# Simpler attention unit order and score banks, plus a rearranged tail of the residual, second-norm and router pipeline across PE, ACT, DVE, Pool and SP

A Trainium2 kernel in raw Bass, reviewed for correctness before it was run.

## The reference

~~~python
import jax, jax.numpy as jnp
from jax import lax
import numpy as np
D_MODEL = 1024
BATCH = 1
SEQ = 1024
DEPTH = 1
CHUNK = 64
Q_BLOCK = 128
HEAD_DIM = 64
N_HEADS_A = 8
N_HEADS_B = 8
IDX_HEADS = 8
IDX_DIM = 64
TOPK_MAX = 256
ROPE_DIM = HEAD_DIM // 4
ROPE_THETA = 500000.0
N_GROUPS = 4
EXPERTS_PER_GROUP = 8
N_EXPERTS = N_GROUPS * EXPERTS_PER_GROUP
TOPK_IN_GROUP = 2
D_EXPERT = 512
EXPERT_BLOCK = 128
RMS_EPS = 1e-6
NEG_INF = -1e30
ATTN_SCALE = HEAD_DIM ** -0.5
IDX_SCALE = IDX_DIM ** -0.5
W_IN_SPLITS = (N_HEADS_A * HEAD_DIM, HEAD_DIM, HEAD_DIM, IDX_HEADS * IDX_DIM, IDX_DIM, IDX_HEADS,
               N_HEADS_B * HEAD_DIM, N_HEADS_B * HEAD_DIM, N_HEADS_B * HEAD_DIM, N_HEADS_B,
               D_MODEL, D_MODEL)
W_IN_COLS = sum(W_IN_SPLITS)
kernel_name = 'hybrid_dsa_fox_hiermoe_adaln_block'
def _split_cols(proj):
    offs = []
    acc = 0
    for w in W_IN_SPLITS[:-1]:
        acc += w
        offs.append(acc)
    return jnp.split(proj, offs, axis=-1)
def rmsnorm(t, g):
    tf = t.astype(jnp.float32)
    tf = tf * lax.rsqrt(jnp.mean(tf * tf, axis=-1, keepdims=True) + RMS_EPS)
    return (tf * g.astype(jnp.float32)).astype(t.dtype)
def modulate(h, shift, scale):
    return h * (1.0 + scale[:, None, :]) + shift[:, None, :]
def rope_tables(positions):
    inv_freq = ROPE_THETA ** (-jnp.arange(0, ROPE_DIM, 2, dtype=jnp.float32) / ROPE_DIM)
    ang = positions.astype(jnp.float32)[..., None] * inv_freq
    return jnp.cos(ang), jnp.sin(ang)
def partial_rope(t, cos, sin):
    extra = t.ndim - 3
    cos = cos.reshape(cos.shape[:2] + (1,) * extra + cos.shape[2:])
    sin = sin.reshape(sin.shape[:2] + (1,) * extra + sin.shape[2:])
    half = ROPE_DIM // 2
    r = t[..., :ROPE_DIM].astype(jnp.float32)
    r1, r2 = r[..., :half], r[..., half:]
    rot = jnp.concatenate([r1 * cos - r2 * sin, r2 * cos + r1 * sin], axis=-1)
    return jnp.concatenate([rot.astype(t.dtype), t[..., ROPE_DIM:]], axis=-1)
def token_mixers(h, cos, sin, w_in, b_forget, w_out_a, w_out_b, w_out):
    B, S, _ = h.shape
    nb = S // Q_BLOCK
    topk = min(TOPK_MAX, S // 4)
    qa, ka, va, qi, ki, wi, qb, kb, vb, fb, ga, gb = _split_cols(h @ w_in)
    qa = partial_rope(qa.reshape(B, S, N_HEADS_A, HEAD_DIM), cos, sin)
    ka = partial_rope(ka, cos, sin)
    qi = partial_rope(qi.reshape(B, S, IDX_HEADS, IDX_DIM), cos, sin)
    ki = partial_rope(ki, cos, sin)
    wi = wi * IDX_HEADS ** -0.5
    chunk_id = jnp.arange(S) // CHUNK
    def blocks(t):
        return jnp.swapaxes(t.reshape((B, nb, Q_BLOCK) + t.shape[2:]), 0, 1)
    def unblock(t):
        return jnp.swapaxes(t, 0, 1).reshape((B, S) + t.shape[3:])
    def dsa_block(args):
        bi, q_blk, qi_blk, wi_blk = args
        q_chunk = (bi * Q_BLOCK + jnp.arange(Q_BLOCK)) // CHUNK
        rel = jnp.einsum('bqhd,bsd->bqhs', qi_blk, ki,
                         preferred_element_type=jnp.float32) * IDX_SCALE
        score = jnp.einsum('bqh,bqhs->bqs', wi_blk.astype(jnp.float32), jax.nn.relu(rel))
        admissible = chunk_id[None, :] <= q_chunk[:, None]
        score = jnp.where(admissible[None], score, NEG_INF)
        _, sel = lax.top_k(score, topk)
        valid = chunk_id[sel] <= q_chunk[None, :, None]
        k_sel = jax.vmap(lambda t, i: t[i])(ka, sel)
        v_sel = jax.vmap(lambda t, i: t[i])(va, sel)
        logit = jnp.einsum('bqhd,bqkd->bqhk', q_blk, k_sel,
                           preferred_element_type=jnp.float32) * ATTN_SCALE
        logit = jnp.where(valid[:, :, None, :], logit, NEG_INF)
        p = jax.nn.softmax(logit, axis=-1).astype(v_sel.dtype)
        return jnp.einsum('bqhk,bqkd->bqhd', p, v_sel)
    oa = unblock(lax.map(dsa_block, (jnp.arange(nb), blocks(qa), blocks(qi), blocks(wi))))
    qb = qb.reshape(B, S, N_HEADS_B, HEAD_DIM)
    kb = kb.reshape(B, S, N_HEADS_B, HEAD_DIM)
    vb = vb.reshape(B, S, N_HEADS_B, HEAD_DIM)
    logf = jax.nn.log_sigmoid(fb.astype(jnp.float32) + b_forget.astype(jnp.float32))
    cum = jnp.cumsum(logf, axis=1)
    cum_t = jnp.swapaxes(cum, 1, 2)
    key_pos = jnp.arange(S)
    def fox_block(args):
        bi, q_blk, cq_blk = args
        q_pos = bi * Q_BLOCK + jnp.arange(Q_BLOCK)
        logit = jnp.einsum('bqhd,bshd->bhqs', q_blk, kb,
                           preferred_element_type=jnp.float32) * ATTN_SCALE
        logit = logit + jnp.swapaxes(cq_blk, 1, 2)[..., None] - cum_t[:, :, None, :]
        causal = key_pos[None, :] <= q_pos[:, None]
        logit = jnp.where(causal[None, None], logit, NEG_INF)
        p = jax.nn.softmax(logit, axis=-1).astype(vb.dtype)
        return jnp.einsum('bhqs,bshd->bqhd', p, vb)
    ob = unblock(lax.map(fox_block, (jnp.arange(nb), blocks(qb), blocks(cum))))
    ya = oa.reshape(B, S, N_HEADS_A * HEAD_DIM) @ w_out_a
    yb = ob.reshape(B, S, N_HEADS_B * HEAD_DIM) @ w_out_b
    merged = jax.nn.sigmoid(ga) * ya + jax.nn.sigmoid(gb) * yb
    return merged @ w_out
def hier_moe(h, w_group, b_group, w_router, b_router, w_e_gate, w_e_up, w_e_down):
    B, S, D = h.shape
    xt = h.reshape(B * S, D)
    N = xt.shape[0]
    g_logits = (xt @ w_group).astype(jnp.float32) + b_group.astype(jnp.float32)
    g_prob = jax.nn.softmax(g_logits, axis=-1)
    grp = jnp.argmax(g_logits, axis=-1)
    p_grp = jnp.take_along_axis(g_prob, grp[:, None], axis=1)[:, 0]
    e_logits = ((xt @ w_router).astype(jnp.float32) + b_router.astype(jnp.float32))
    e_logits = e_logits.reshape(N, N_GROUPS, EXPERTS_PER_GROUP)
    e_in = jnp.take_along_axis(e_logits, grp[:, None, None], axis=1)[:, 0]
    top_v, top_i = lax.top_k(e_in, TOPK_IN_GROUP)
    gate_w = jax.nn.softmax(top_v, axis=-1) * p_grp[:, None]
    eid = grp[:, None] * EXPERTS_PER_GROUP + top_i
    A = N * TOPK_IN_GROUP
    flat_e = eid.reshape(-1)
    flat_tok = jnp.repeat(jnp.arange(N, dtype=jnp.int32), TOPK_IN_GROUP)
    flat_w = gate_w.reshape(-1)
    order = jnp.argsort(flat_e)
    se, stok, sw = flat_e[order], flat_tok[order], flat_w[order]
    counts = jnp.bincount(flat_e, length=N_EXPERTS)
    start = jnp.cumsum(counts) - counts
    padded = (counts + EXPERT_BLOCK - 1) // EXPERT_BLOCK * EXPERT_BLOCK
    pend = jnp.cumsum(padded)
    pstart = pend - padded
    dest = pstart[se] + (jnp.arange(A) - start[se])
    P = (A + EXPERT_BLOCK - 1) // EXPERT_BLOCK * EXPERT_BLOCK + N_EXPERTS * EXPERT_BLOCK
    n_blocks = P // EXPERT_BLOCK
    tok_buf = jnp.zeros((P,), jnp.int32).at[dest].set(stok)
    w_buf = jnp.zeros((P,), jnp.float32).at[dest].set(sw)
    block_e = jnp.minimum(jnp.searchsorted(pend, jnp.arange(n_blocks) * EXPERT_BLOCK, side='right'),
                          N_EXPERTS - 1)
    def expert_block(args):
        e, toks = args
        xb = xt[toks]
        hid = jax.nn.silu(xb @ w_e_gate[e]) * (xb @ w_e_up[e])
        return hid @ w_e_down[e]
    y_buf = lax.map(expert_block, (block_e, tok_buf.reshape(n_blocks, EXPERT_BLOCK)))
    contrib = (y_buf.reshape(P, D) * w_buf[:, None]).astype(xt.dtype)
    y = jnp.zeros_like(xt).at[tok_buf].add(contrib)
    return y.reshape(B, S, D)
def setup_inputs(seed: int = 0) -> dict:
    key = jax.random.key(seed)
    ks = jax.random.split(key, 24)
    L, D = DEPTH, D_MODEL
    def nrm(k, shape, scale):
        return jax.random.normal(k, shape, jnp.float32) * scale
    x = nrm(ks[0], (BATCH, SEQ, D), 1.0)
    c = nrm(ks[1], (BATCH, D), 1.0)
    start = jax.random.randint(ks[2], (BATCH, 1), 0, 64, dtype=jnp.int32) * CHUNK
    positions = (start + jnp.arange(SEQ, dtype=jnp.int32)[None, :]).astype(jnp.int32)
    return {
        'x': x,
        'c': c,
        'positions': positions,
        'w_mod': nrm(ks[3], (L, D, 6 * D), D ** -0.5),
        'b_mod': nrm(ks[4], (L, 6 * D), 0.02),
        'g_mix': 1.0 + nrm(ks[5], (L, D), 0.02),
        'w_in': nrm(ks[6], (L, D, W_IN_COLS), D ** -0.5),
        'b_forget': 2.0 + nrm(ks[7], (L, N_HEADS_B), 0.5),
        'w_out_a': nrm(ks[8], (L, N_HEADS_A * HEAD_DIM, D), (N_HEADS_A * HEAD_DIM) ** -0.5),
        'w_out_b': nrm(ks[9], (L, N_HEADS_B * HEAD_DIM, D), (N_HEADS_B * HEAD_DIM) ** -0.5),
        'w_out': nrm(ks[10], (L, D, D), D ** -0.5),
        'g_ffn': 1.0 + nrm(ks[11], (L, D), 0.02),
        'w_group': nrm(ks[12], (L, D, N_GROUPS), D ** -0.5),
        'b_group': nrm(ks[13], (L, N_GROUPS), 0.01),
        'w_router': nrm(ks[14], (L, D, N_EXPERTS), D ** -0.5),
        'b_router': nrm(ks[15], (L, N_EXPERTS), 0.01),
        'w_e_gate': nrm(ks[16], (L, N_EXPERTS, D, D_EXPERT), D ** -0.5),
        'w_e_up': nrm(ks[17], (L, N_EXPERTS, D, D_EXPERT), D ** -0.5),
        'w_e_down': nrm(ks[18], (L, N_EXPERTS, D_EXPERT, D), D_EXPERT ** -0.5),
        'g_final': 1.0 + nrm(ks[19], (D,), 0.02),
    }
def reference(x, c, positions, w_mod, b_mod, g_mix, w_in, b_forget, w_out_a, w_out_b, w_out,
              g_ffn, w_group, b_group, w_router, b_router, w_e_gate, w_e_up, w_e_down, g_final):
    cos, sin = rope_tables(positions)
    c_act = jax.nn.silu(c)
    for l in range(DEPTH):
        mod = c_act @ w_mod[l] + b_mod[l]
        sh1, sc1, gt1, sh2, sc2, gt2 = jnp.split(mod, 6, axis=-1)
        h = modulate(rmsnorm(x, g_mix[l]), sh1, sc1)
        x = x + gt1[:, None, :] * token_mixers(h, cos, sin, w_in[l], b_forget[l],
                                               w_out_a[l], w_out_b[l], w_out[l])
        h = modulate(rmsnorm(x, g_ffn[l]), sh2, sc2)
        x = x + gt2[:, None, :] * hier_moe(h, w_group[l], b_group[l], w_router[l], b_router[l],
                                           w_e_gate[l], w_e_up[l], w_e_down[l])
    return rmsnorm(x, g_final)
_drawn_inputs = setup_inputs
def setup_inputs(seed=0):
    import zlib
    import numpy as np
    out = dict(_drawn_inputs(seed))
    spreads = {}
    factors = {'b_group': 6.754, 'b_router': 4.293, 'g_final': 2.839}
    for name, (base, spread) in spreads.items():
        noise = np.random.default_rng([zlib.crc32(name.encode()), seed]).standard_normal(out[name].shape)
        drawn = base * np.exp(spread * noise) if base else spread * noise
        out[name] = __import__('jax').numpy.asarray(drawn.astype(out[name].dtype))
    for name, factor in factors.items():
        out[name] = (out[name] * factor).astype(out[name].dtype)
    return out
~~~

## The kernel before

This version passed the check below.

Parts that the change does not touch are left out, as marked.

~~~python
from contextlib import ExitStack
import numpy as np
import concourse.bass as bass
from concourse import mybir
F32 = mybir.dt.float32
F32R = mybir.dt.float32r
BF16 = mybir.dt.bfloat16
F16 = mybir.dt.float16
I32 = mybir.dt.int32
ALU = mybir.AluOpType
ACT = mybir.ActivationFunctionType
AX = mybir.AxisListType
ds = bass.ds
P = 128
D = 1024
S = 1024
KT = D // P
TT = S // P
HD = 64
NH = 8
PAIRS = NH // 2
ROPE = HD // 4
HALF = ROPE // 2
THETA = 500000.0
CHUNK = 64
TOPK = 256
NG, EPG = 4, 8
NE = NG * EPG
FE = 512
NSEL = 2
NT = 2
TB = P // NT
DQ = D // NT
FQ = FE // NT
NX = DQ // P
NH_T = FQ // P
AHEAD = 2 * NT
SETS = 3
BLOCKS = (S * NSEL // TB + NE + AHEAD - 1) // AHEAD * AHEAD
RUN = S // TB
MORE = 5
ROWS = BLOCKS + AHEAD
ORDER = [g * EPG + e for e in range(EPG) for g in range(NG)]
EPS = 1e-6
NEG = -1e30
U = 1024
C_QA, C_KA, C_VA, C_QI, C_KI, C_WI = 0, 512, 576, 640, 1152, 1216
C_QB, C_KB, C_VB, C_F, C_GA, C_GB = 1224, 1736, 2248, 2760, 2768, 3792
P_KI, P_WI, P_F, P_KA, P_VA, P_N = 0, 64, 72, 80, 144, 208
W_KA, W_QI, W_KI, W_F, W_N = 0, 128, 640, 712, 720
B0 = TOPK // P
NSB = TT - B0
WB = [(b + 1) * P for b in range(TT)]
MOFF = [P * b * (b + 1) // 2 for b in range(TT)]
MTOT = P * TT * (TT + 1) // 2
UNITS = [("b", p, b) for p in range(PAIRS) for b in range(TT - 1, -1, -1)]
UNITS += [("a", p, b) for p in range(PAIRS) for k in range(TT // 2) for b in (TT - 1 - k, k)]
N_B, N_U = PAIRS * TT, 2 * PAIRS * TT
LEAD = 3
SCORE_PAIRS = (TT - TOPK // P) * NH // 2
CHUNKS = [(k, a) for k in range(SCORE_PAIRS) for a in range(0, (TOPK // P + 2 * k // NH + 1) * P, 512)]
LAST_CHUNK = {k: c for c, (k, a) in enumerate(CHUNKS)}
CHUNK_BANKS = ((0, 2), (1, 3), (4, 5))
PIECE_AFTER = (4, 8, 14, 20, 25, 30, 34, 37)
BITS = 31
N_G = NT * KT
O_ORDER = [(1, 0), (1, 1), (1, 2), (1, 3), (0, 0), (0, 1), (0, 2), (0, 3)]
SPLIT_AT = {N_B + 14 + j: j for j in range(6)}
SPLIT_AT[N_U - TT + 3] = 6
A2_AT = N_B + TT + 4
SPLIT_DONE = KT
Y_GROUPS = {0: ((0, 0), (1, 0), (0, 1), (1, 1)), 1: ((2, 0),), 2: ((2, 1),)}
Y_GROUPS.update({t: ((t, 0), (t, 1)) for t in range(3, TT)})
Y_ORDER = [y for t in range(TT) for y in Y_GROUPS[t]]
WOUT_DONE = [2 * SPLIT_DONE + KT, 2 * SPLIT_DONE + 2 * KT + 4]
M_DONE = [WOUT_DONE[0] + 2, WOUT_DONE[0] + 4] + [WOUT_DONE[1] + 2 * (t - 1) for t in range(2, TT)]
GATE_SLOTS, QA_SLOTS, QK_SLOTS, V_SLOTS = range(1, KT), range(KT, KT + 2), range(KT + 2, KT + 6), range(KT + 6, KT + 8)
SLOTS = KT + 8
SLOT_COLS = [(C_GA + m * P, C_GB + m * P) for m in range(KT)]
# ... lines 80 to 82 left out
N_GATES = 4 + 2 * (KT - 1)
QA_BANKS = (6, 7, 4, 5, 0, 1, 2, 3)
MOD_ROWS = {(1, 0): (0, 1), (1, 1): (2, 3), (2, 0): (4, 5), (6, 0): (6, 7)}
CUM_AT, CUM_TURNED_AT = 2, 4
PT = 8
def key_groups(n):
    b = UNITS[n][2]
    return [range(k, min(k + 2, b + 1)) for k in range(0, b + 1, 2)]
GROUP_AT = [0]
for _n in range(N_U):
    GROUP_AT.append(GROUP_AT[-1] + len(key_groups(_n)))
SCORE_SET = [0]
for _n in range(1, N_U):
    SCORE_SET.append(1 - SCORE_SET[-1] if max(UNITS[_n][2], UNITS[_n - 1][2]) < 4 else 0)
def turn_bank(k):
    return (7, 4, 5)[k % 3]
class Tally:
    def __init__(self, sem):
        self.sem, self.n, self.i, self.per, self.n0 = sem, 0, None, 0, 0
    def up(self, ins, by=1):
        ins.then_inc(self.sem, by)
        self.n += by
        return self.now()
    def now(self):
        return self.n if self.i is None else self.i * self.per + self.n
    def enter(self, i, per):
# ... lines 109 to 113 left out
def build(nc, x, c, positions, w_mod, b_mod, g_mix, w_in, b_forget, w_out_a, w_out_b, w_out, g_ffn,
# ... lines 115 to 118 left out
    h2_d = nc.dram_tensor("h2_rows", (S, D), F32).ap()
    y_d = nc.dram_tensor("sum_rows", (S + P, D), F32).ap()
    h2_q = h2_d.rearrange("s (q d) -> (s q) d", q=NT)
    y_q = y_d.rearrange("s (q d) -> (s q) d", q=NT)
    cum_d = nc.dram_tensor("cum_rows", (NH, S), F32).ap()
    gate_d = nc.dram_tensor("gate_rows", (2 * KT, P, S), F32).ap()
    mod_d = nc.dram_tensor("mod_rows", (4, D), F32).ap()
    with ExitStack() as ctx:
        def sb(name, shape, dt=F32):
            return ctx.enter_context(nc.sbuf_tensor(name, shape, dt))
        def sem(name):
            return ctx.enter_context(nc.semaphore(name))
# ... lines 131 to 134 left out
        with nc.sbuf_tensor("arena", [P, 51 * U], F32) as arena:
            pass
        with ExitStack() as spans:
            quads = [spans.enter_context(nc.sbuf_tensor(f"rounded_quad{u}", [P, 4 * U], F32R)) for u in range(0, 48, 4)]
        with ExitStack() as spans:
            spans.enter_context(nc.sbuf_tensor("first_unit", [P, U], F32))
            pairs = [spans.enter_context(nc.sbuf_tensor(f"rounded_pair{u}", [P, 2 * U], F32R)) for u in range(1, 51, 2)]
        with ExitStack() as spans:
            plain_quads = [spans.enter_context(nc.sbuf_tensor(f"plain_quad{u}", [P, 4 * U], F32)) for u in (0, 4)]
        with ExitStack() as spans:
            spans.enter_context(nc.sbuf_tensor("first_units", [P, U], F32))
            plain_pairs = [spans.enter_context(nc.sbuf_tensor(f"plain_pair{u}", [P, 2 * U], F32)) for u in range(1, 51, 2)]
# ... lines 147 to 162 left out
        ps = ctx.enter_context(nc.psum_tensor("ps", [P, 8, 512], F32))
# ... lines 164 to 443 left out
        N_IU = NSB * NH
        block = ctx.enter_context(nc.Block())
        @block.sync
        def _(sp):
# ... lines 448 to 517 left out
            for p in range(1, PAIRS - 1):
                sp.wait_ge(lg_done, 2 * TT * p)
                bias_rows(p + 1)
            sp.wait_ge(pv_done, GROUP_AT[N_B])
# ... lines 522 to 524 left out
            for j, row in enumerate((mod_d[1:2, :], mod_d[2:3, :], g_ffn[0:1, :])):
                sp.dma_start(cols_m[:, j, :], row.rearrange("o (t p) -> p (o t)", p=P), allow_slow_non_contiguous=True).then_inc(mod_out, 16)
            def weights_o(u):
                m, z = u % KT, u % 4
# ... lines 529 to 541 left out
            for z in range(2):
                sp.wait_ge(gate_out[z], 16 * KT)
            sp.wait_ge(lg_done, 2 * N_U)
            for u in range(4):
                if u >= 1:
# ... lines 547 to 557 left out
            for t in range(TT):
                if t == 4:
                    sp.wait_ge(mg_done, 2 + N_G)
                sp.dma_start(x1[t], x_v[t]).then_inc(x_in[t], 16)
            sp.dma_start(wgr[:, :, 0:NG], w_group[0].rearrange("(t q) n -> q t n", q=P), allow_slow_non_contiguous=True).then_inc(r_in, 16)
            sp.dma_start(wgr[:, :, NG:NG + NE], w_router[0].rearrange("(t q) n -> q t n", q=P), allow_slow_non_contiguous=True).then_inc(r_in, 16)
            sp.dma_start(bgr[:, 0:NG], b_group[0:1, :].to_broadcast([P, NG])).then_inc(r_in, 16)
            sp.dma_start(bgr[:, NG:NG + NE], b_router[0:1, :].to_broadcast([P, NE])).then_inc(r_in, 16)
# ... lines 566 to 570 left out
            def weights_dn(c, e):
                sp.dma_start(w_dn[c].rearrange("p (q t) n -> p q t n", q=NT),
                             w_e_down[0, ORDER[e]:ORDER[e] + 1].rearrange("o (q p t) n -> p (o q) t n", q=NT, p=P)).then_inc(wdn_in[c], 16)
            weights_gu(0, 0, ((0, 1), (1, 0)))
            sp.wait_ge(y_ps, 4)
            weights_gu(0, 0, ((0, 0),))
            for t in range(TT):
                sp.wait_ge(x1_ok, 2 * t + 2)
                sp.dma_start(y_d[t * P:(t + 1) * P, :], x1[t]).then_inc(x1_out, 16)
                sp.wait_ge(h2_ok, 2 * t + 2)
                sp.dma_start(h2_d[t * P:(t + 1) * P, :], h2[t % 2]).then_inc(h2_out[t % 2], 16)
            sp.wait_ge(x1_ok, 2 * TT)
            sp.dma_start(gfin, g_final.rearrange("(o n) -> o n", o=1).to_broadcast([P, D])).then_inc(gf_in, 16)
            sp.wait_ge(y_ps, 2 * TT)
            weights_gu(0, 0, ((1, 1),))
            sp.wait_ge(x1_out, 16 * TT)
            sp.wait_ge(ssq_ok, 2 * TT)
            sp.wait_ge(h2t_ps, 2 * TT)
            sp.wait_ge(ms_ok, 2 * TT)
# ... lines 590 to 612 left out
        def _(pool):
            chain = Tally(pool_chain)
            def link(ins):
                pool.wait_ge(pool_chain, chain.up(ins))
            for j in range(HALF):
                pool.memset(invf[:, j:j + 1], float(np.float32(THETA) ** np.float32(-2 * j / ROPE))).then_inc(freq_ok, 1)
            for b in range(NSB):
                pool.memset(wm[:, b:b + 1], float(WB[B0 + b] - TOPK + 1)).then_inc(freq_ok, 1)
            pool.memset(ident[:], 0.0).then_inc(pool_chain, 1)
            pool.memset(upper[:], 1.0).then_inc(pool_chain, 1)
            pool.memset(ones[:], 1.0).then_inc(consts, 1)
            chain.n = 2
            pool.wait_ge(pool_chain, 2)
            pool.affine_select(out=ident[:], in_=ident[:], compare_op=ALU.not_equal, fill=1.0, base=0,
                               pattern=[[-1, P]], channel_multiplier=1).then_inc(consts, 1)
# ... lines 628 to 634 left out
            for t in range(TT):
# ... lines 636 to 643 left out
                chain.up(pool.tensor_scalar(wi[:, t, :], kraw[t % 2][:, P_WI:P_WI + NH], float(np.float32(NH ** -0.5)), None, ALU.mult))
                pool.wait_ge(pool_chain, chain.now())
                pool.tensor_tensor(fall[:, t, :], kraw[t % 2][:, P_F:P_F + NH], bfb, ALU.add).then_inc(k_spread, 1)
            pool.wait_ge(ip_ps, TT)
# ... lines 648 to 650 left out
            for n in range(N_B):
                _, p, b = UNITS[n]
                if n % TT == 0:
                    pool.wait_ge(row_in[p % 2], 32 * (p // 2 + 1))
                else:
                    pool.wait_ge(lg_done, 2 * n)
                for z in range(2):
                    diagonal = bias[p % 2][z][:, b * P:(b + 1) * P]
                    pool.affine_select(out=diagonal, in_=diagonal, compare_op=ALU.is_ge, fill=NEG, base=0,
                                       pattern=[[-1, P]], channel_multiplier=1).then_inc(mask_ok, 1)
            pool.wait_ge(lg_ok, TT + 1)
            rows = h2[(TT - 1) % 2]
            for h in (slice(0, 512), slice(512, 1024)):
                chain.up(pool.tensor_scalar(rows[:, h], rows[:, h], rstd[:, TT - 1:TT], None, ALU.mult))
            for k, h in enumerate((slice(0, 512), slice(512, 1024))):
                pool.wait_ge(pool_chain, chain.now() - 1 + k)
                pool.tensor_tensor(rows[:, h], rows[:, h], sh2[:, h], ALU.add).then_inc(h2_ok, 1)
            pool.wait_ge(yab_ps, N_G)
            pool.wait_ge(x1_ok, 2 * TT)
            pool.wait_ge(h2t_ps, 2 * TT)
            pool.wait_ge(ssq_ok, 2 * TT)
            pool.wait_ge(x1_out, 16 * TT)
            chain.up(pool.memset(strict, 1.0))
            chain.up(pool.memset(oneb, 1.0))
            link(pool.memset(later, 1.0))
            chain.up(pool.memset(later[:, :, 0:1], 0.0))
            chain.up(pool.iota(i4, [[1, NG]], base=0, channel_multiplier=0, allow_small_or_imprecise_dtypes=True))
            chain.up(pool.iota(i8, [[1, EPG]], base=0, channel_multiplier=0, allow_small_or_imprecise_dtypes=True))
            chain.up(pool.iota(ib, [[1, ROWS]], base=0, channel_multiplier=0, allow_small_or_imprecise_dtypes=True))
            chain.up(pool.iota(iq, [[0, NT], [1, TB]], base=0, channel_multiplier=0, allow_small_or_imprecise_dtypes=True))
            chain.up(pool.iota(trash, [[1, 1]], base=S * NT + NT, channel_multiplier=1, allow_small_or_imprecise_dtypes=True))
            link(pool.iota(tokf, [[0, 2], [P, TT]], base=1, channel_multiplier=1, allow_small_or_imprecise_dtypes=True))
            pool.affine_select(out=strict, in_=strict, compare_op=ALU.is_gt, fill=0.0, base=0,
                               pattern=[[1, P]], channel_multiplier=-1).then_inc(dc_ok, 1)
            for z in range(2):
                pool.wait_ge(h2_out[z], 16 * TT // 2)
            def gather(b, q):
                pool.tensor_copy(idx_g[q], table[:, ds(b, 1), 1]).then_inc(idxg_ok, 1)
                pool.wait_ge(idxg_ok, b + 1)
                pool.sem_inc(stand, 1)
                pool.indirect_dma_start(xg[q], None, h2_q, bass.IndirectOffsetOnAxis(idx_g[q], 0), bounds_check=S * NT - 1, oob_is_err=False).then_inc(xg_in[q], 16)
            def scatter_rows(b, q):
                pool.tensor_copy(idx_s[q], table[:, ds(b, 1), 1:3].rearrange("p o f -> p (o f)")).then_inc(idxs_ok, 1)
            pool.wait_ge(table_ok, 1)
# ... lines 695 to 722 left out
        def _(act):
            act.wait_ge(mrow_ps, 1)
            act.activation(sil, ps[:, 7, 16:16 + KT], ACT.Exp, scale=-1.0).then_inc(silu_e, 1)
            def square(t):
                act.wait_ge(x_in[t], 16)
# ... lines 728 to 730 left out
            def turned_x(t):
                act.wait_ge(xt_ps, 2 * t + 1)
                act.activation(hT[t][:, 0:4, :], ps[:, 2 * t % 6, :].rearrange("p (j m) -> p j m", j=4), ACT.Copy).then_inc(xt_act, 1)
            square(0)
            for t in range(TT):
                if t + 1 < TT:
                    square(t + 1)
                act.wait_ge(ms_ok, t + 1)
                act.activation(rstd[:, t:t + 1], ssq[:, t:t + 1], ACT.Sqrt).then_inc(sqrt_ok, 1)
                if t >= 1:
                    turned_x(t - 1)
            turned_x(TT - 1)
            for i, bank in enumerate((6, 4)):
                act.wait_ge(mrow_ps, i + 3)
                act.activation(mrow[i][0:1, :], ps[0:1, bank, :], ACT.Copy).then_inc(mrow_ok, 1)
            act.wait_ge(mod1_ok, 2)
            act.wait_ge(xt_dve, TT)
            for kt in (0, 3, 6):
                for half in range(2):
                    act.activation(hT4[half][:, :, kt, :], hT4[half][:, :, kt, :], ACT.Identity, bias=sh1[:, kt:kt + 1], scale=a1[:, kt:kt + 1]).then_inc(xt_act, 1)
            act.wait_ge(ang_ok, 1)
            act.activation(sin2[:, :, 0, :], angr, ACT.Sin).then_inc(sin_ok, 1)
            act.activation(cos2[:, :, 0, :], angr, ACT.Sin, scale=0.5).then_inc(sin_ok, 1)
            act.wait_ge(consts, 3)
            def project_out(t):
# ... lines 756 to 761 left out
                q_rows = qtm[t % 2].rearrange("p h d -> p (h d)")
                act.activation(kraw[t % 2][:, P_KI:P_KA], second[:, W_KI - 512:W_N - 512], ACT.Copy).then_inc(q_copied, 1)
                act.activation(kraw[t % 2][:, P_KA:P_N], first[:, W_KA:W_QI], ACT.Copy).then_inc(q_copied, 1)
                act.activation(q_rows[:, 0:512 - W_QI], first[:, W_QI:512], ACT.Copy).then_inc(q_copied, 1)
                act.activation(q_rows[:, 512 - W_QI:512], second[:, 0:W_KI - 512], ACT.Copy).then_inc(q_copied, 1)
            def turned_out(t):
                act.wait_ge(it_ps, t + 1)
                act.activation(qiT[:, :, t * P:(t + 1) * P], ps[:, 4 + t % 2, :].rearrange("p (j m) -> p j m", j=4),
                               ACT.Copy).then_inc(it_copied, 1)
                act.activation(kT[:, :, t * P:(t + 1) * P], ps[:, 6 + t % 2, 0:2 * P].rearrange("p (j m) -> p j m", j=2),
                               ACT.Copy).then_inc(it_copied, 1)
# ... lines 773 to 842 left out
            def high_o(j, half):
                g, kt = O_ORDER[j]
                if half == 0:
                    act.wait_ge(o_done, (kt + 1) * TT if g == 1 else N_B + (kt + 1) * TT)
                act.activation(o_hi[half][g][kt], oT[g][kt][:, half * 512:half * 512 + 512], ACT.Copy).then_inc(hhi_ok, 1)
            def high_w(u):
                act.wait_ge(wo_in[u % 4], 32 * (u // 4) + 32)
                act.activation(w_hi[u % 4], w_raw[u % 4], ACT.Copy).then_inc(whi_ok, 1)
            for c in range(1, len(CHUNKS)):
                positive(c)
# ... lines 853 to 859 left out
            act.wait_ge(f_ready, 1)
            act.activation(fl, fe, ACT.Exp, scale=-1.0).then_inc(f_exp, 1)
            act.wait_ge(f_exp, 1)
            act.activation(fe, fl, ACT.Ln, bias=1.0).then_inc(f_exp, 1)
# ... lines 864 to 900 left out
            def high_out(kt, n):
                act.wait_ge(wout_in[2 * n + kt // 4], 16)
                act.activation(wout_hi[n][kt], wout[:, kt, n * 512:(n + 1) * 512], ACT.Copy).then_inc(hhi_ok, 1)
            def high_m(t):
                act.wait_ge(mg_done, 2 + (t // 4 + 1) * KT)
                for h in range(2):
                    act.activation(m_hi[t][h], mT[:, 4 * h:4 * h + 4, t * P:(t + 1) * P], ACT.Copy).then_inc(hhi_ok, 1)
            for u in range(N_G):
                if u + 1 < N_G:
# ... lines 910 to 917 left out
                        high_out(kt, 0)
            act.wait_ge(yab_ps, N_G - 1)
            high_m(0)
            high_m(1)
            for kt in range(KT):
                high_out(kt, 1)
            act.wait_ge(yab_ps, N_G)
            high_m(2)
            high_m(3)
            def squares(t):
                act.wait_ge(x1_ok, 2 * t + 2)
                if t >= 1:
                    act.wait_ge(ssq_ok, TT + t)
                act.activation(sqj, x1[t], ACT.Square, accum_out=ssq[:, t:t + 1]).then_inc(ssq_ok, 1)
                act.wait_ge(ms_ok, TT + t + 1)
                act.activation(rstd[:, t:t + 1], ssq[:, t:t + 1], ACT.Sqrt).then_inc(sqrt_ok, 1)
            for t in range(TT + 1):
                if 2 <= t < TT - 2:
                    act.wait_ge(y_ps, 2 * t + 2)
                    high_m(t + 2)
                if t < TT - 1:
                    squares(t)
                if t >= 1:
                    u = t - 1
                    for h in range(2):
                        act.wait_ge(h2t_ps, 2 * u + h + 1)
                        if u >= 2:
                            act.wait_ge(lg_ps, u)
                        act.activation(h2T[u % 2][h], ps[:, 4 + h, :], ACT.Copy).then_inc(h2t_ok, 1)
            squares(TT - 1)
            act.wait_ge(g_sub, 1)
            act.activation(ex4, ex4, ACT.Exp).then_inc(g_e, 1)
            act.wait_ge(g_sub, 2)
            act.activation(ee, ee, ACT.Exp).then_inc(g_e, 1)
            act.wait_ge(used_ok, 1)
            used = act.value_load(n_used[0:1, :], min_val=1, max_val=BLOCKS)
            def xt_copy(b, read):
                act.wait_ge(rows_ps, b + 1)
                if read is not None:
                    act.wait_ge(gu_ps, read)
                act.activation(xT.rearrange("q a n -> q (a n)"), ps[:, 0, 0:DQ], ACT.Copy).then_inc(xt_c, 1)
            def gate_exp(b, z):
                act.wait_ge(gu_ps, b + 1)
                act.activation(sg[z], ps[:, 2, 0:FQ], ACT.Sigmoid).then_inc(gexp_e, 1)
            def hid_turned(b):
                act.wait_ge(ht_ps, b + 1)
                act.activation(hidT.rearrange("q a n -> q (a n)"), ps[:, 4, 0:FQ], ACT.Copy).then_inc(ht_ok, 1)
            def row_copy(q, n):
                act.wait_ge(xg_in[q], n)
                act.activation(xrow, xg[q], ACT.Copy).then_inc(xg_ok, 1)
            row_copy(0, 16)
            xt_copy(0, None)
# ... lines 970 to 984 left out
            for t in range(TT):
# ... lines 986 to 989 left out
                act.wait_ge(ms_ok, 2 * TT + t + 1)
                act.activation(rstd[:, t:t + 1], ssq[:, t:t + 1], ACT.Sqrt).then_inc(sqrt_ok, 1)
        @block.tensor
        def _(pe):
# ... lines 994 to 1107 left out
            def running_gates():
                pe.wait_ge(f_pre, 1)
                pe.wait_ge(mrow_ok, 8)
                pe.matmul(ps[:, 6, 0:TT * NH], upper[:], fl.rearrange("p a b -> p (a b)"), start=True, stop=False)
                pe.matmul(ps[:, 6, 0:TT * NH], ones[:], fx.rearrange("p a b -> p (a b)"), start=False, stop=True).then_inc(cum_ps, 1)
            def running_gates_turned():
                pe.wait_ge(cum_sb, 1)
# ... lines 1115 to 1126 left out
            def mod_row(n):
# ... lines 1128 to 1132 left out
                if n >= 2:
                    pe.wait_ge(mrow_ok, n + 1)
                pe.matmul(ps[0:1, 6 + n % 2, :], ones[:, 0:1], acc[2 + n // 2][:, n % 2 * 512:n % 2 * 512 + 512], start=True, stop=True).then_inc(mrow_ps, 1)
            def qa_tile(q):
                s, t = KT + q // TT, q % TT
# ... lines 1138 to 1177 left out
            def scores(n):
                kind, p, b = UNITS[n]
                if kind == "b":
                    q, k = raw[p]
                    if n == 0:
                        pe.wait_ge(raw_ok, 2 * PAIRS)
                else:
                    q, k = qaT[p // 2][:, p % 2, :], kT[:, 1, :]
                    if n == N_B:
                        pe.wait_ge(qat_ok, TT)
                pe.wait_ge(lg_done, 2 * n - 2 if n and SCORE_SET[n] != SCORE_SET[n - 1] and b < 4 and UNITS[n - 1][2] < 4 else 2 * n)
                for a in range(0, WB[b], 512):
                    e = min(a + 512, WB[b])
                    for z in range(2):
                        half = slice(z * HD, (z + 1) * HD)
                        m = pe.matmul(ps[:, 2 * z + a // 512 + SCORE_SET[n], 0:e - a], q[half, b * P:(b + 1) * P], k[half, a:e], start=True, stop=True)
                m.then_inc(qk_done, 1)
            def turn_p(n, f):
                k, keys = GROUP_AT[n] + f, key_groups(n)[f]
                if f == 0:
                    pe.wait_ge(n_done, 2 * n + 2)
                if k == 0:
                    pe.wait_ge(v_ok, 8)
                if k >= 3:
                    pe.wait_ge(pt_copied, k - 2)
# ... lines 1203 to 1236 left out
            for n in range(-LEAD, N_U + 1):
# ... lines 1238 to 1246 left out
                if n >= 1:
                    for f in range(len(key_groups(n - 1))):
                        values(n - 1, f)
            pe.wait_ge(o_done, N_U)
            for u in range(N_G):
                half, z, bank = u // KT, u % 4, 2 * (u % 4)
                pe.wait_ge(mg_done, max(2, u - 1))
                pe.wait_ge(wlo_ok, u + 1)
                for g in (1, 0):
                    pe.wait_ge(hlo_ok, SPLIT_DONE * (half + 1) - (4 if g == 1 and half == 0 else 0))
                    for kt in range(4):
                        rows = slice(g * 512 + kt * P, g * 512 + (kt + 1) * P)
                        m = three_products(ps[:, bank + g, :], w_hi[z][:, rows], w_lo[z][:, rows],
                                           o_hi[half][g][kt], o_lo[half][g][kt], kt == 0, kt == 3)
                m.then_inc(yab_ps, 1)
            def h2_turned(u):
                for h in range(2):
                    pe.wait_ge(x1_ok, 2 * u + h + 1)
# ... lines 1265 to 1269 left out
                    m.then_inc(h2t_ps, 1)
            def router_logits(u):
                pe.wait_ge(lg_ok, max(3, u + 2) if u else 2)
                for kt in range(KT):
                    if kt % 4 == 0:
# ... lines 1275 to 1277 left out
            for t in range(TT + 2):
                if t == 2:
                    pe.wait_ge(lg_ok, 1)
                    pe.matmul(ps[:, 7, 0:NG + NE], ones[:], sums_r, start=True, stop=True).then_inc(lg_ps, 1)
                for r, n in Y_GROUPS.get(t, ()):
                    if (r, n) in ((0, 0), (1, 0)):
                        pe.wait_ge(mg_done, 2 + N_G - 3 + r)
                    if r >= 2:
                        pe.wait_ge(yt_ok, 2 * (r - 2) + n + 1)
                    pe.wait_ge(hlo_ok, max(WOUT_DONE[n], M_DONE[r]))
                    rows = slice(r * P, (r + 1) * P)
                    for kt in range(KT):
                        m = three_products(ps[:, 2 * (r % 2) + n, :], m_hi[r][kt // 4][:, kt % 4, :], m_lo[kt][:, rows],
                                           wout_hi[n][kt], wout_lo[n][kt], kt == 0, kt == KT - 1)
                    m.then_inc(y_ps, 1)
                if t == TT:
                    router_logits(TT - 2)
                if 1 <= t <= TT:
                    h2_turned(t - 1)
                if t >= 2 and t != TT:
                    router_logits(min(t - 2, TT - 1))
            pe.wait_ge(m_ok, 1)
            pe.wait_ge(dc_ok, 1)
            ranks = ps[:, 0, 0:TT * NE].rearrange("q (e t) -> q e t", t=TT)
            pe.matmul(ranks, strict, mb[:, :, 1:TT + 1], start=True, stop=False)
            pe.matmul(ranks, oneb, mx[:, :, 0:TT], start=False, stop=True)
            pe.matmul(ps[:, 1, 0:NE], oneb, mx[:, :, TT], start=True, stop=True).then_inc(rank_ps, 1)
            for j in range(2 * TT):
                if j % TT == 0:
                    pe.wait_ge(hot_ok, 1 + j // TT)
# ... lines 1308 to 1389 left out
        def _(dve):
# ... lines 1391 to 1547 left out
            for blk in range(B0, TT):
                chain.up(dve.memset(sc[0:CHUNK, MOFF[blk] + WB[blk] - CHUNK:MOFF[blk] + WB[blk]], NEG))
            dve.wait_ge(dve_chain, chain.now())
            scb = [sc[:, MOFF[b]:MOFF[b] + WB[b]] for b in range(B0, TT)]
            def count_block(op, thr, b):
                if b >= 2:
                    dve.wait_ge(dve_chain, chain.now() - 1)
                chain.up(dve.tensor_scalar(junk[b % 2][:, 0:WB[B0 + b]], scb[b], thr(b), None, op, ALU.add,
                                           accum_out=cnt[:, b:b + 1]))
            def count(op, thr):
                for b in range(NSB):
                    count_block(op, thr, b)
                dve.wait_ge(dve_chain, chain.now())
            dve.wait_ge(freq_ok, HALF + NSB)
            dve.wait_ge(gate_ps, 2)
# ... lines 1563 to 1579 left out
            def bit_keep():
                dve.wait_ge(dve_chain, chain.now())
                link(dve.tensor_tensor(cnt.bitcast(I32), cnt, kneed, ALU.is_ge))
                link(dve.copy_predicated(thr_bits, cnt.bitcast(I32), cand))
            root = float(HD ** -0.5)
            def largest(n):
# ... lines 1586 to 1590 left out
                else:
                    dve.wait_ge(v_ps, n + 5)
                for z in range(2):
                    u = 2 * (n % TT) + z
                    if kind == "b":
                        added = bias[p % 2][z][:, 0:w]
                        dve.wait_ge(mask_ok, 2 * n + z + 1)
                    else:
                        added = sc[:, MOFF[b]:MOFF[b] + w]
                    dve.tensor_tensor_reduce(lg[n % 4][z][:, 0:w], ps[:, 2 * z + SCORE_SET[n]:2 * z + 2, :].rearrange("p a n -> p (a n)")[:, 0:w],
                                             added, -1.0 if kind == "b" else -root, 3e38, ALU.add, ALU.min,
                                             nmax[:, u:u + 1]).then_inc(lg_done, 1)
            def inverse(n):
                u = 2 * (n % TT)
                dve.wait_ge(p_done, 2 * n + 2)
                dve.reciprocal(rinv[:, u:u + 2], rs[:, u:u + 2]).then_inc(r_ok, 1)
            def scaled(n):
                b = UNITS[n][2]
                dve.wait_ge(r_ok, n + 1)
# ... lines 1610 to 1617 left out
            def signs_back():
                link(dve.tensor_tensor(thr_bits, thr_bits, sigma, ALU.mult))
                for b in range(NSB):
                    chain.up(dve.tensor_scalar(scb[b], scb[b], sigma[:, b:b + 1], None, ALU.mult))
                dve.wait_ge(dve_chain, chain.now())
            def count_above():
                count(ALU.is_gt, lambda b: thr_bits[:, b:b + 1])
# ... lines 1625 to 1704 left out
            low_o(KT - 1, 0)
            dve.wait_ge(dve_chain, chain.now())
            dve.sem_inc(mg_done, 2)
            def low_out(kt, n):
# ... lines 1709 to 1717 left out
            for u in range(N_G):
# ... lines 1719 to 1729 left out
                for g in range(2):
                    chain.up(dve.tensor_tensor(e[:, g, :], e[:, g, :], ps[:, bank + g, :], ALU.mult))
                dve.wait_ge(dve_chain, chain.now())
                dve.tensor_tensor(mT[:, u % KT, u // KT * 512:u // KT * 512 + 512], e[:, 0, :], e[:, 1, :], ALU.add).then_inc(mg_done, 1)
            low_m(0)
# ... lines 1735 to 1739 left out
            dve.wait_ge(r_in, 64)
            def route_in(u):
                dve.wait_ge(lg_ps, u + 2)
                if u == 0:
                    dve.wait_ge(lg_ok, 3)
                dve.scalar_tensor_tensor(lgt[:, u, :], ps[:, 6 + u % 2, 0:NG + NE], rstd[:, u:u + 1], bgr, ALU.mult, ALU.add).then_inc(lg_ok, 1)
            def router_scaled():
                dve.wait_ge(r_in, 64)
# ... lines 1748 to 1750 left out
                link(dve.scalar_tensor_tensor(scale, scale, 1.0, gain, ALU.add, ALU.mult))
                dve.tensor_reduce(sums_r, router_t.rearrange("p t e -> p e t"), AX.X, ALU.add).then_inc(lg_ok, 1)
                dve.wait_ge(dve_chain, chain.now())
                dve.tensor_tensor(wgr, wgr, scale.unsqueeze(2).to_broadcast([P, KT, NG + NE]), ALU.mult).then_inc(lg_ok, 1)
            def router_shifted():
                dve.wait_ge(lg_ps, 1)
                dve.tensor_tensor(bgr, bgr, ps[:, 7, 0:NG + NE], ALU.add).then_inc(lg_ok, 1)
            for t in range(TT):
                for n in range(2):
# ... lines 1760 to 1767 left out
                    dve.tensor_tensor(x1[t][:, cols], x1[t][:, cols], ytmp[:, cols], ALU.add).then_inc(x1_ok, 1)
                if 2 <= t < TT - 2:
                    low_m(t + 2)
                if t >= 2:
                    dve.wait_ge(h2_out[t % 2], 16 * (t // 2))
                halves = (slice(0, 512), slice(512, 1024))
                for k, h in enumerate(halves):
                    dve.wait_ge(x1_ok, 2 * t + k + 1)
                    chain.up(dve.tensor_tensor(h2[t % 2][:, h], x1[t][:, h], a2[:, h], ALU.mult))
                dve.wait_ge(ssq_ok, TT + t + 1)
                dve.tensor_scalar(ssq[:, t:t + 1], ssq[:, t:t + 1], 1.0 / D, EPS, ALU.mult, ALU.add).then_inc(ms_ok, 1)
                dve.wait_ge(sqrt_ok, TT + t + 1)
                link(dve.reciprocal(rstd[:, t:t + 1], rstd[:, t:t + 1]))
                for h in halves if t < TT - 1 else ():
                    dve.scalar_tensor_tensor(h2[t % 2][:, h], h2[t % 2][:, h], rstd[:, t:t + 1], sh2[:, h], ALU.mult, ALU.add).then_inc(h2_ok, 1)
                if t == 0:
                    router_scaled()
                elif t == 1:
                    router_shifted()
                else:
                    route_in(t - 2)
            route_in(TT - 2)
            route_in(TT - 1)
            dve.wait_ge(dc_ok, 1)
            dve.wait_ge(lg_ok, TT + 3)
            grp, exl = lgt[:, :, 0:NG], lgt[:, :, NG:NG + NE]
            def first_of_max(vals, n, top, key, iota, onehot):
                link(dve.tensor_reduce(top, vals, AX.X, ALU.max))
                link(dve.tensor_tensor(key, vals, top.unsqueeze(2).to_broadcast([P, TT, n]), ALU.is_equal))
                link(dve.scalar_tensor_tensor(key, key, -2.0 * n, iota.unsqueeze(1).to_broadcast([P, TT, n]), ALU.mult, ALU.add))
# ... lines 1798 to 1812 left out
            for k in range(2):
                chain.up(dve.tensor_tensor(ohe[k].rearrange("q t (e g) -> q t g e", g=NG), oh4.unsqueeze(3).to_broadcast([P, TT, NG, EPG]),
                                           oh8[k].unsqueeze(2).to_broadcast([P, TT, NG, EPG]), ALU.mult))
            dve.wait_ge(dve_chain, chain.now())
            link(dve.tensor_tensor(mb[:, :, 1:TT + 1].rearrange("q e t -> q t e"), ohe[0], ohe[1], ALU.add))
            dve.tensor_tensor_scan(mx.rearrange("q e t -> q (e t)"), later.rearrange("q e t -> q (e t)"),
# ... lines 1819 to 1835 left out
            for k in range(2):
                chain.up(dve.tensor_tensor(ohe[k], ohe[k], em, ALU.mult))
            dve.wait_ge(dve_chain, chain.now())
            for k in range(2):
                chain.up(dve.tensor_reduce(dstf[:, k, :], ohe[k], AX.X, ALU.add))
            dve.wait_ge(dve_chain, chain.now())
            link(dve.tensor_copy(dsti, dstf.rearrange("q k t -> q (k t)")))
            chain.up(dve.tensor_scalar(slot_q, dsti, TB - 1, None, ALU.bitwise_and))
# ... lines 1844 to 1920 left out
_INS = ['x', 'c', 'positions', 'w_mod', 'b_mod', 'g_mix', 'w_in', 'b_forget', 'w_out_a', 'w_out_b', 'w_out', 'g_ffn',
        'w_group', 'b_group', 'w_router', 'b_router', 'w_e_gate', 'w_e_up', 'w_e_down', 'g_final']
_OUTS = [((1, S, D), 'float32')]
def kernel(**inputs):
# ... lines 1925 to 1930 left out
    for name in _INS:
        a = _np.ascontiguousarray(inputs[name])
        arrays[f"in_{name}_dram"] = a
        args.append(nc.dram_tensor(f"in_{name}_dram", a.shape, _mybir.dt.from_np(a.dtype), kind="ExternalInput").ap())
    for i, (shape, dtype) in enumerate(_OUTS):
        dt = _mybir.dt.from_np(_np.dtype(dtype))
        args.append(nc.dram_tensor(f"out_{i}_dram", shape, dt, kind="ExternalOutput").ap())
# ... lines 1938 to 1942 left out
~~~

## The change

The second attention mixer now visits its query blocks in the same descending order as the first. Every unit uses one fixed set of score banks, so the alternating-bank bookkeeping goes away. In the router tail, PE turns row tile 6 and computes earlier router logits between the last two output products, and DVE takes router logits in before it waits for the square sum. The last row tile's normalisation moves off Pool's early path: ACT multiplies by the reciprocal root, Pool adds the shift after building its constants, and SP stores the rows after that.

~~~diff
--- before.py
+++ after.py
@@ -53,9 +53,9 @@
 WB = [(b + 1) * P for b in range(TT)]
 MOFF = [P * b * (b + 1) // 2 for b in range(TT)]
 MTOT = P * TT * (TT + 1) // 2
 UNITS = [("b", p, b) for p in range(PAIRS) for b in range(TT - 1, -1, -1)]
-UNITS += [("a", p, b) for p in range(PAIRS) for k in range(TT // 2) for b in (TT - 1 - k, k)]
+UNITS += [("a", p, b) for p in range(PAIRS) for b in range(TT - 1, -1, -1)]
 N_B, N_U = PAIRS * TT, 2 * PAIRS * TT
 LEAD = 3
 SCORE_PAIRS = (TT - TOPK // P) * NH // 2
 CHUNKS = [(k, a) for k in range(SCORE_PAIRS) for a in range(0, (TOPK // P + 2 * k // NH + 1) * P, 512)]
@@ -90,11 +90,8 @@
     return [range(k, min(k + 2, b + 1)) for k in range(0, b + 1, 2)]
 GROUP_AT = [0]
 for _n in range(N_U):
     GROUP_AT.append(GROUP_AT[-1] + len(key_groups(_n)))
-SCORE_SET = [0]
-for _n in range(1, N_U):
-    SCORE_SET.append(1 - SCORE_SET[-1] if max(UNITS[_n][2], UNITS[_n - 1][2]) < 4 else 0)
 def turn_bank(k):
     return (7, 4, 5)[k % 3]
 class Tally:
     def __init__(self, sem):
@@ -576,9 +573,9 @@
             weights_gu(0, 0, ((0, 0),))
             for t in range(TT):
                 sp.wait_ge(x1_ok, 2 * t + 2)
                 sp.dma_start(y_d[t * P:(t + 1) * P, :], x1[t]).then_inc(x1_out, 16)
-                sp.wait_ge(h2_ok, 2 * t + 2)
+                sp.wait_ge(h2_ok, 2 * t + 2 if t < TT - 1 else 2 * TT + 2)
                 sp.dma_start(h2_d[t * P:(t + 1) * P, :], h2[t % 2]).then_inc(h2_out[t % 2], 16)
             sp.wait_ge(x1_ok, 2 * TT)
             sp.dma_start(gfin, g_final.rearrange("(o n) -> o n", o=1).to_broadcast([P, D])).then_inc(gf_in, 16)
             sp.wait_ge(y_ps, 2 * TT)
@@ -657,15 +654,8 @@
                 for z in range(2):
                     diagonal = bias[p % 2][z][:, b * P:(b + 1) * P]
                     pool.affine_select(out=diagonal, in_=diagonal, compare_op=ALU.is_ge, fill=NEG, base=0,
                                        pattern=[[-1, P]], channel_multiplier=1).then_inc(mask_ok, 1)
-            pool.wait_ge(lg_ok, TT + 1)
-            rows = h2[(TT - 1) % 2]
-            for h in (slice(0, 512), slice(512, 1024)):
-                chain.up(pool.tensor_scalar(rows[:, h], rows[:, h], rstd[:, TT - 1:TT], None, ALU.mult))
-            for k, h in enumerate((slice(0, 512), slice(512, 1024))):
-                pool.wait_ge(pool_chain, chain.now() - 1 + k)
-                pool.tensor_tensor(rows[:, h], rows[:, h], sh2[:, h], ALU.add).then_inc(h2_ok, 1)
             pool.wait_ge(yab_ps, N_G)
             pool.wait_ge(x1_ok, 2 * TT)
             pool.wait_ge(h2t_ps, 2 * TT)
             pool.wait_ge(ssq_ok, 2 * TT)
@@ -681,8 +671,12 @@
             chain.up(pool.iota(trash, [[1, 1]], base=S * NT + NT, channel_multiplier=1, allow_small_or_imprecise_dtypes=True))
             link(pool.iota(tokf, [[0, 2], [P, TT]], base=1, channel_multiplier=1, allow_small_or_imprecise_dtypes=True))
             pool.affine_select(out=strict, in_=strict, compare_op=ALU.is_gt, fill=0.0, base=0,
                                pattern=[[1, P]], channel_multiplier=-1).then_inc(dc_ok, 1)
+            for k, h in enumerate((slice(0, 512), slice(512, 1024))):
+                pool.wait_ge(h2_ok, 2 * TT - 1 + k)
+                rows = h2[(TT - 1) % 2][:, h]
+                pool.tensor_tensor(rows, rows, sh2[:, h], ALU.add).then_inc(h2_ok, 1)
             for z in range(2):
                 pool.wait_ge(h2_out[z], 16 * TT // 2)
             def gather(b, q):
                 pool.tensor_copy(idx_g[q], table[:, ds(b, 1), 1]).then_inc(idxg_ok, 1)
@@ -923,29 +917,37 @@
                 high_out(kt, 1)
             act.wait_ge(yab_ps, N_G)
             high_m(2)
             high_m(3)
-            def squares(t):
+            def square_of(t):
                 act.wait_ge(x1_ok, 2 * t + 2)
                 if t >= 1:
                     act.wait_ge(ssq_ok, TT + t)
                 act.activation(sqj, x1[t], ACT.Square, accum_out=ssq[:, t:t + 1]).then_inc(ssq_ok, 1)
+            def root(t):
                 act.wait_ge(ms_ok, TT + t + 1)
                 act.activation(rstd[:, t:t + 1], ssq[:, t:t + 1], ACT.Sqrt).then_inc(sqrt_ok, 1)
             for t in range(TT + 1):
                 if 2 <= t < TT - 2:
                     act.wait_ge(y_ps, 2 * t + 2)
                     high_m(t + 2)
                 if t < TT - 1:
-                    squares(t)
+                    square_of(t)
+                    root(t)
+                elif t == TT:
+                    square_of(TT - 1)
                 if t >= 1:
                     u = t - 1
                     for h in range(2):
                         act.wait_ge(h2t_ps, 2 * u + h + 1)
                         if u >= 2:
                             act.wait_ge(lg_ps, u)
                         act.activation(h2T[u % 2][h], ps[:, 4 + h, :], ACT.Copy).then_inc(h2t_ok, 1)
-            squares(TT - 1)
+            root(TT - 1)
+            act.wait_ge(lg_ok, TT + 2)
+            for h in (slice(0, 512), slice(512, 1024)):
+                rows = h2[(TT - 1) % 2][:, h]
+                act.activation(rows, rows, ACT.Copy, scale=rstd[:, TT - 1:TT]).then_inc(h2_ok, 1)
             act.wait_ge(g_sub, 1)
             act.activation(ex4, ex4, ACT.Exp).then_inc(g_e, 1)
             act.wait_ge(g_sub, 2)
             act.activation(ee, ee, ACT.Exp).then_inc(g_e, 1)
@@ -1184,14 +1186,14 @@
                 else:
                     q, k = qaT[p // 2][:, p % 2, :], kT[:, 1, :]
                     if n == N_B:
                         pe.wait_ge(qat_ok, TT)
-                pe.wait_ge(lg_done, 2 * n - 2 if n and SCORE_SET[n] != SCORE_SET[n - 1] and b < 4 and UNITS[n - 1][2] < 4 else 2 * n)
+                pe.wait_ge(lg_done, 2 * n)
                 for a in range(0, WB[b], 512):
                     e = min(a + 512, WB[b])
                     for z in range(2):
                         half = slice(z * HD, (z + 1) * HD)
-                        m = pe.matmul(ps[:, 2 * z + a // 512 + SCORE_SET[n], 0:e - a], q[half, b * P:(b + 1) * P], k[half, a:e], start=True, stop=True)
+                        m = pe.matmul(ps[:, 2 * z + a // 512, 0:e - a], q[half, b * P:(b + 1) * P], k[half, a:e], start=True, stop=True)
                 m.then_inc(qk_done, 1)
             def turn_p(n, f):
                 k, keys = GROUP_AT[n] + f, key_groups(n)[f]
                 if f == 0:
@@ -1289,14 +1291,17 @@
                     for kt in range(KT):
                         m = three_products(ps[:, 2 * (r % 2) + n, :], m_hi[r][kt // 4][:, kt % 4, :], m_lo[kt][:, rows],
                                            wout_hi[n][kt], wout_lo[n][kt], kt == 0, kt == KT - 1)
                     m.then_inc(y_ps, 1)
-                if t == TT:
-                    router_logits(TT - 2)
-                if 1 <= t <= TT:
+                    if (r, n) == (TT - 1, 0):
+                        h2_turned(t - 1)
+                        router_logits(t - 2)
+                if t == TT - 1:
+                    router_logits(t - 1)
+                if 1 <= t <= TT and t != TT - 1:
                     h2_turned(t - 1)
-                if t >= 2 and t != TT:
-                    router_logits(min(t - 2, TT - 1))
+                if 2 <= t < TT - 1 or t == TT + 1:
+                    router_logits(t - 2)
             pe.wait_ge(m_ok, 1)
             pe.wait_ge(dc_ok, 1)
             ranks = ps[:, 0, 0:TT * NE].rearrange("q (e t) -> q e t", t=TT)
             pe.matmul(ranks, strict, mb[:, :, 1:TT + 1], start=True, stop=False)
@@ -1596,9 +1601,9 @@
                         added = bias[p % 2][z][:, 0:w]
                         dve.wait_ge(mask_ok, 2 * n + z + 1)
                     else:
                         added = sc[:, MOFF[b]:MOFF[b] + w]
-                    dve.tensor_tensor_reduce(lg[n % 4][z][:, 0:w], ps[:, 2 * z + SCORE_SET[n]:2 * z + 2, :].rearrange("p a n -> p (a n)")[:, 0:w],
+                    dve.tensor_tensor_reduce(lg[n % 4][z][:, 0:w], ps[:, 2 * z:2 * z + 2, :].rearrange("p a n -> p (a n)")[:, 0:w],
                                              added, -1.0 if kind == "b" else -root, 3e38, ALU.add, ALU.min,
                                              nmax[:, u:u + 1]).then_inc(lg_done, 1)
             def inverse(n):
                 u = 2 * (n % TT)
@@ -1773,8 +1778,10 @@
                 halves = (slice(0, 512), slice(512, 1024))
                 for k, h in enumerate(halves):
                     dve.wait_ge(x1_ok, 2 * t + k + 1)
                     chain.up(dve.tensor_tensor(h2[t % 2][:, h], x1[t][:, h], a2[:, h], ALU.mult))
+                if t >= 2:
+                    route_in(t - 2)
                 dve.wait_ge(ssq_ok, TT + t + 1)
                 dve.tensor_scalar(ssq[:, t:t + 1], ssq[:, t:t + 1], 1.0 / D, EPS, ALU.mult, ALU.add).then_inc(ms_ok, 1)
                 dve.wait_ge(sqrt_ok, TT + t + 1)
                 link(dve.reciprocal(rstd[:, t:t + 1], rstd[:, t:t + 1]))
@@ -1783,10 +1790,8 @@
                 if t == 0:
                     router_scaled()
                 elif t == 1:
                     router_shifted()
-                else:
-                    route_in(t - 2)
             route_in(TT - 2)
             route_in(TT - 1)
             dve.wait_ge(dc_ok, 1)
             dve.wait_ge(lg_ok, TT + 3)
~~~

## The check

The check is the build for the chip, then a run in the instruction-level simulator with its race detector on. The run must end, and the outputs must be finite and agree with the reference within bounds. The ways it can end:

A. it passes
B. a data race: two accesses to the same memory (SBUF, PSUM or DRAM) that nothing orders, a PSUM bank conflict among them
C. a semaphore race: a wait that different increments can meet, or an increment or clear that is not ordered with a wait and can change what the wait sees
D. deadlock or hang: instructions wait on each other for ever, whether the build finds the cycle, the simulator stops, or the run times out
E. NaN or inf turns up in an output or on the way
F. wrong values: finite, but they differ from the reference by more than the check allows
G. a read of memory that was never written or still holds another tile's data, or an access out of bounds
H. the build refuses the kernel: no space, an operand or instruction that the hardware rules do not allow, or a check of the builder such as low-precision accumulation
I. the chip stops the program with an error

## The review, before the run

**Attention units.** `UNITS` still holds 64 entries with eight blocks per pair, so the visible `o_done`, `lg_done` and `GROUP_AT[N_B]` totals do not move. `scores(n)` writes banks `2 * z + a // 512` (0,1 and 2,3) after `pe.wait_ge(lg_done, 2 * n)`. That means both DVE reductions of unit n-1 have finished reading. The reduction reads `ps[:, 2 * z:2 * z + 2, :]`, which are the same banks. `nmax` is indexed by `n % TT` and `lg` by `n % 4`, so neither depends on the block order. The remaining risk is an unshown use of `SCORE_SET` or a mask finished in the old order.

**PE tail.** `h2_turned` runs for 0..5 at t=1..6, for 6 inside t=7, and for 7 at t=8. `router_logits` runs for 0..4 at t=2..6, for 5 and 6 at t=7, and for 7 at t=9. Each runs once and in order. Logits(5) needs `lg_ok` 7, which is `route_in(3)` in DVE's t=5. Logits(6) needs 8, which is `route_in(4)` in DVE's t=6. Neither needs y(7,1), so the new position closes no cycle.

**DVE.** `route_in(t - 2)` now precedes the `ssq_ok` wait and needs `lg_ps >= t`. That comes from PE's iteration t, through ACT's copy in its iteration t-1, which needs only DVE's t-1. There is no deadlock. `lg_ok` ends at 2+1+8 = 11, matching `TT + 3`.

**ACT.** `square_of(7)` waits for `x1_ok` 16, and `root(7)` for `ms_ok` 16. `act.wait_ge(lg_ok, TT + 2)` is 10, which is `route_in(6)`. That follows the linked reciprocal of column 7, and the link's `dve_chain` wait also covers the two h2 multiplies. The ACT reads of `rstd` and `h2` are therefore ordered. A `Copy` with a per-partition scale looks legal.

**SP and Pool progress.** SP issues the x1 store of tile 7 before it waits for `h2_ok` 18, so Pool's `x1_out` wait can be met. The total is 14 (DVE) + 2 (ACT) + 2 (Pool) = 18. Pool's constants are now written before it reads `sh2`. They could already be written while the h2 store was in flight, so they should not overlap `h2`. Overlap with `sh2` cannot be excluded from the visible lines.

**Least trusted: `h2_ok` in the last tile.** DVE brings it to 14, and `lg_ok` orders both ACT increments after that. ACT then does two `activation(rows, rows, ACT.Copy, scale=...)` calls, each with `.then_inc(h2_ok, 1)`. Pool runs:

`pool.wait_ge(h2_ok, 2 * TT - 1 + k)` then `pool.tensor_tensor(rows, rows, sh2[:, h], ALU.add).then_inc(h2_ok, 1)`.

For k=0 the wait is 15, and only ACT's first half can supply it. Pool's first add then increments the same semaphore that Pool waits on next.

For k=1 the wait is 16. It can be met by 14 + ACT half 0 + ACT half 1, as intended. It can also be met by 14 + ACT half 0 + Pool half 0, with ACT half 1 still running. Nothing orders ACT's second increment against Pool's first.

So Pool's in-place add on columns 512..1023 has no guaranteed edge from ACT's in-place scaling of those columns. In practice ACT's second half probably finishes first. The Trainium skill's GPSIMD page puts a two-input Pool operation at about 2.6 cycles per element, while the ScalarE page gives about one cycle per element. The numbers would then come out right, but the order rests on speed alone. The old code avoided this: Pool waited on `lg_ok`, then on its own `pool_chain`, and touched `h2_ok` only as an output.

SP's wait for 18 needs all the increments and is sound. The mixed-producer wait for 16 is what a race detector should report. It may instead appear as a data race on the second half of `h2[1]`.

Chances: A 0.10, B 0.12, C 0.68, D 0.03, E 0.01, F 0.02, G 0.01, H 0.03, I 0.00.

Forecast: C.

## The result

The version failed with a semaphore race.

~~~text
SemaphoreRace: Pool (I-1207) waits for semaphore $139 h2_ok >= 16, which can be met by Activation (I-3020) (incremented it to 16) and also by Pool (I-1205) (incremented it to 17): on hardware the wait may pass after either.
~~~

## The repair

A later version passed the same check. Against the failing version:

~~~diff
--- before.py
+++ after.py
@@ -666,20 +666,20 @@
             chain.up(pool.memset(later[:, :, 0:1], 0.0))
             chain.up(pool.iota(i4, [[1, NG]], base=0, channel_multiplier=0, allow_small_or_imprecise_dtypes=True))
             chain.up(pool.iota(i8, [[1, EPG]], base=0, channel_multiplier=0, allow_small_or_imprecise_dtypes=True))
             chain.up(pool.iota(ib, [[1, ROWS]], base=0, channel_multiplier=0, allow_small_or_imprecise_dtypes=True))
             chain.up(pool.iota(iq, [[0, NT], [1, TB]], base=0, channel_multiplier=0, allow_small_or_imprecise_dtypes=True))
             chain.up(pool.iota(trash, [[1, 1]], base=S * NT + NT, channel_multiplier=1, allow_small_or_imprecise_dtypes=True))
             link(pool.iota(tokf, [[0, 2], [P, TT]], base=1, channel_multiplier=1, allow_small_or_imprecise_dtypes=True))
             pool.affine_select(out=strict, in_=strict, compare_op=ALU.is_gt, fill=0.0, base=0,
                                pattern=[[1, P]], channel_multiplier=-1).then_inc(dc_ok, 1)
-            for k, h in enumerate((slice(0, 512), slice(512, 1024))):
-                pool.wait_ge(h2_ok, 2 * TT - 1 + k)
+            pool.wait_ge(h2_ok, 2 * TT)
+            for h in (slice(0, 512), slice(512, 1024)):
                 rows = h2[(TT - 1) % 2][:, h]
                 pool.tensor_tensor(rows, rows, sh2[:, h], ALU.add).then_inc(h2_ok, 1)
             for z in range(2):
                 pool.wait_ge(h2_out[z], 16 * TT // 2)
             def gather(b, q):
                 pool.tensor_copy(idx_g[q], table[:, ds(b, 1), 1]).then_inc(idxg_ok, 1)
                 pool.wait_ge(idxg_ok, b + 1)
                 pool.sem_inc(stand, 1)
                 pool.indirect_dma_start(xg[q], None, h2_q, bass.IndirectOffsetOnAxis(idx_g[q], 0), bounds_check=S * NT - 1, oob_is_err=False).then_inc(xg_in[q], 16)
~~~

## Why

**The count.** `h2_ok` has three producers in the failing version.

- DVE runs `for h in halves if t < TT - 1 else ():` and increments twice for each of t = 0..6, which gives 14.
- ACT adds two at the end: `act.activation(rows, rows, ACT.Copy, scale=rstd[:, TT - 1:TT]).then_inc(h2_ok, 1)`, once per half. Its `act.wait_ge(lg_ok, TT + 2)` places both after DVE's 14.
- Pool adds the last two, one per half, for a total of 18.

**The fault.** Pool's new loop waits on the semaphore that it also raises:

`pool.wait_ge(h2_ok, 2 * TT - 1 + k)`
`pool.tensor_tensor(rows, rows, sh2[:, h], ALU.add).then_inc(h2_ok, 1)`

For k = 0 the threshold is 15. Only ACT's first half can lift the count from 14 to 15, because Pool has not yet issued an add. That wait is sound.

For k = 1 the threshold is 16. By then Pool's first add has been issued, and two increments compete to be the sixteenth:

- 14 + ACT half 0 + ACT half 1 = 16, which is the intended order;
- 14 + ACT half 0 + Pool half 0 = 16, with ACT half 1 unfinished.

Of ACT's two halves, Pool's first add waits for the first alone, so nothing orders it against ACT's second half. In the simulated run ACT came first. The message says Activation "incremented it to 16" and Pool "incremented it to 17". The checker objects because the other order is equally allowed, so the wait "may pass after either".

What the wait should protect is columns 512..1023 of `h2[1]`. ACT scales them in place by `rstd`, and Pool then adds `sh2` in place. If Pool's own increment meets the wait, that order is lost.

**The repair.** It replaces the per-half wait with one wait before the loop:

`pool.wait_ge(h2_ok, 2 * TT)`
`for h in (slice(0, 512), slice(512, 1024)):`

When Pool reaches this wait it has issued no increment of `h2_ok`. The only way to 16 is then 14 from DVE plus both from ACT. After it, both halves are known to be scaled, and the second add needs no further wait.

This is a cure. It adds the missing edge from ACT's second scaling to Pool's second add instead of hiding the report. What it gives up is starting Pool's first add while ACT still scales the second half. Replacing `enumerate` with a plain loop only follows from `k` no longer being used.

**Lines that the repair left alone.** The repair diff touches only this loop, and the repaired version passed. So the rest of the change stands under this check as written:

- the new `UNITS` order and the removal of `SCORE_SET`;
- the moved `h2_turned` and `router_logits` calls;
- the earlier `route_in`;
- the split into `square_of` and `root`;
- ACT's scaling, and SP's wait for `2 * TT + 2`, which needs all 18 increments.

The version before the change did not have the fault. Pool waited on `lg_ok` and then on its own `pool_chain`, and it raised `h2_ok` only as an output.

**Not settled.** A separate semaphore for ACT's two increments, with Pool waiting for 1 and then 2, would keep the half-by-half overlap if the kernel can still allocate one; this was not run. It is also not shown whether the detector would have reported a data race on the second half of `h2[1]`, since the semaphore race came first.

## On a chip

It could do harm: if Pool's first add completes before ACT's second scaling does, Pool may add `sh2` to columns 512..1023 before or during the scaling, and the last tile's rows in `h2_d` could then be wrong with no error. By the rates in the Trainium skill's GPSIMD and ScalarE pages, ACT's half should usually finish first, so the failure may be rare or never seen. The possibility rests on the code and on the tool's words "on hardware the wait may pass after either"; no chip run is shown.

## The review in hindsight

The review named the right place and the right letter. The deciding step was to write the threshold of 16 as a sum of producers and look for a second sum: "It can also be met by 14 + ACT half 0 + Pool half 0, with ACT half 1 still running." It then checked that "Nothing orders ACT's second increment against Pool's first", which is the condition that the tool reported.

It also treated the favourable timing correctly. It said that ACT's half probably finishes first, and still did not count speed as an order. It kept the wait for 15 and SP's wait for 18 apart from the faulty one, and the repaired version, which leaves SP's wait alone, bears that out for SP's wait; the repair removes the wait for 15, and the tool's message names only the wait for 16.

One small claim went further than the visible lines. That "the link's `dve_chain` wait also covers the two h2 multiplies" depends on DVE's `link`, which is not printed; only Pool's `link` is. The repaired version passed with that part unchanged, so the claim did no harm.

## What to carry to other kernels

When work moves between engines and an instruction becomes both a waiter on a semaphore and a producer of it, write each threshold as a sum of increments and ask whether a different set reaches the same number. A wait for a count proves that a given increment has happened only if that count cannot be reached without it. Waiting for the other engine's whole contribution before adding your own is what the repair here does; a semaphore for each producer is another form to consider (not run here). In either case write the sums again for the new waits. Favourable engine speeds do not satisfy the race detector.
